# A change to a kernel

A Trainium2 kernel in Tile. Each change is traced through the code before it is run; then its result is given, and at the end why.

## The inputs

From the reference program:

~~~python
D_MODEL = 1024
BATCH = 1
SEQ = 256
DEPTH = 1
MEM_LEN = 256
D_MIX = D_MODEL
D_RWKV = D_MIX // 2
D_CONV = D_MIX - D_RWKV
RWKV_HEAD = 64
RWKV_HEADS = D_RWKV // RWKV_HEAD
CONV_WIDTH = 31
DECAY_LORA = 64
AAA_LORA = 64
MV_LORA = 32
GATE_LORA = 128
XA_HEADS = 4
XA_HEAD_DIM = D_MODEL // XA_HEADS
D_FF = -(-8 * D_MODEL // (3 * 256)) * 256
RMS_EPS = 1e-6
LN_EPS = 1e-5
GN_EPS = 64e-5
DECAY_SCALE = math.exp(-0.5)
N_RWKV_COLS = 3 * D_RWKV + DECAY_LORA + AAA_LORA + GATE_LORA
N_IN_FIRST = 2 * D_CONV + N_RWKV_COLS
N_IN_REST = N_IN_FIRST + MV_LORA
DEPTH_2 = 2
N_MIXERS = 2
N_A_LAYERS = (DEPTH_2 + N_MIXERS - 1) // N_MIXERS
N_B_LAYERS = DEPTH_2 // N_MIXERS
ATTN_HEAD_DIM = 128
ATTN_HEADS = D_MODEL // ATTN_HEAD_DIM
MOBA_BLOCK = 256
MOBA_TOPK = 3
Q_CHUNK = 128
ROPE_THETA = 10000.0
SSM_EXPAND = 2
SSM_D_INNER = SSM_EXPAND * D_MODEL
SSM_HEAD_DIM = 64
SSM_HEADS = SSM_D_INNER // SSM_HEAD_DIM
SSM_GROUPS = 8
SSM_HEADS_PER_GROUP = SSM_HEADS // SSM_GROUPS
def setup_inputs(seed=0):
    out = dict(first_inputs(seed))
    for name, value in second_inputs(seed + 1).items():
        if name != "x":
            out[name + "_2"] = value
    return out
def setup_inputs(seed=0):
    import zlib
    import numpy as np
    out = dict(_drawn_inputs(seed))
    spreads = {}
    factors = {'conv_ln_b': 3.551,
     'k_k': 7.281,
     'lnx_b': 4.956,
     'ffn1_norm_2': 3.38,
     'ffn2_norm_2': 3.835,
     'attn_q_norm_2': 8.0,
     'attn_k_norm_2': 8.0,
     'ssm_conv_b_2': 4.496,
     'ssm_norm_2': 8.103}
    for name, (base, spread) in spreads.items():
        noise = np.random.default_rng([zlib.crc32(name.encode()), seed]).standard_normal(out[name].shape)
        drawn = base * np.exp(spread * noise) if base else spread * noise
        out[name] = __import__('jax').numpy.asarray(drawn.astype(out[name].dtype))
    for name, factor in factors.items():
        out[name] = (out[name] * factor).astype(out[name].dtype)
    return out
~~~

## The kernel

This version passes the check below. Parts that the changes do not touch are left out, as marked.

~~~python
import math
from contextlib import ExitStack
import numpy as np
import concourse.bass as bass
import concourse.tile as tile
from concourse import mybir
F32 = mybir.dt.float32
F32R = mybir.dt.float32r
I32 = mybir.dt.int32
AF = mybir.ActivationFunctionType
ALU = mybir.AluOpType
AX = mybir.AxisListType
PSUM = bass.MemoryType.PSUM
ADD, SUB, MUL, MAX, MIN, POW = ALU.add, ALU.subtract, ALU.mult, ALU.max, ALU.min, ALU.pow
# ... lines 15 to 49 left out
    same = (p // 64) == (f // 64)
# ... lines 51 to 70 left out
def bmid(ap, n):
    return ap.unsqueeze(1).broadcast_to([ap.shape[0], n, ap.shape[1]])
def blast(ap, n):
    s = list(ap.shape)
    return ap.unsqueeze(len(s)).broadcast_to(s + [n])
# ... lines 76 to 79 left out
def _build(ctx, nc, tc, a):
    def mkpool(n, b, **k):
        return ctx.enter_context(tc.tile_pool(name=n, bufs=b, **k))
    cp = mkpool("cp", 1)
    praw = mkpool("praw", 2)
    pw = mkpool("pw", 4)
    p8 = mkpool("p8", 7)
    pr8 = mkpool("pr8", 1)
# ... lines 88 to 91 left out
    psb = mkpool("psb", 4, space=PSUM)
    mixing = ExitStack()
    psa = mixing.enter_context(tc.tile_pool(name="psu", bufs=3, space=PSUM))
    psf = mixing.enter_context(tc.tile_pool(name="psf", bufs=1, space=PSUM))
    V, S, G, PE = nc.vector, nc.scalar, nc.gpsimd, nc.tensor
# ... lines 97 to 106 left out
    def small(n):
        return pt.tile([128, n], F32, name="sm", tag="sm")
    def bank(pool=psb):
        return pool.tile([128, 2, 256], F32, name="bk", tag="bk" if pool is psb else "acc")
# ... lines 111 to 119 left out
    raw0 = praw.tile([128, 2048], F32, name="raw")
# ... lines 121 to 139 left out
    def rw(n, w):
        return row[:, ROW[n] - 512:ROW[n] - 512 + w]
# ... lines 142 to 145 left out
    def unit(src, wide=False, ahead=False, eng=None):
        nunit[0] += 1
        if wide and nunit[0] % 3 == 0:
            r = pr8.tile([128, 2048], F32, name="raw8")
        else:
            r = praw.tile([128, 2048], F32, name="raw")
        nc.sync.dma_start(r, src)
        if ahead:
            h = p8.tile([128, 2048], F32R, name="wh8", tag="s8")
            l = p8.tile([128, 2048], F32R, name="wl8", tag="s8")
            for i in range(2):
                c = slice(i * 1024, i * 1024 + 1024)
                S.copy(h[:, c], r[:, c])
                V.tensor_tensor(l[:, c], r[:, c], f(h[:, c]), SUB)
            return [h[:, 0:1024], h[:, 1024:2048]], [l[:, 0:1024], l[:, 1024:2048]]
        hs, ls = [], []
        for i in range(2):
            c = slice(i * 1024, i * 1024 + 1024)
            h = pw.tile([128, 1024], F32R, name="wh")
            S.copy(h, r[:, c])
            l = pw.tile([128, 1024], F32R, name="wl")
            (eng or V).tensor_tensor(l, r[:, c], f(h), SUB)
            hs.append(h)
            ls.append(l)
        return hs, ls
    class Unit(list):
        def __init__(self, src, ahead=False, eng=None):
            super().__init__(([], []))
            self.src, self.ahead, self.eng, self.n, self.dead = src, ahead, eng or V, 0, set()
        def load(self):
            nunit[0] += 1
            p, n = (pr8, "raw8") if nunit[0] % 3 == 0 else (praw, "raw")
            self.raw = p.tile([128, 2048], F32, name=n)
            nc.sync.dma_start(self.raw, self.src)
        def cast(self):
            c = slice(self.n * 1024, self.n * 1024 + 1024)
            if self.ahead:
                if self.n == 0:
                    self.t = p8.tile([128, 2048], F32R, name="wh8", tag="s8"), p8.tile([128, 2048], F32R, name="wl8", tag="s8")
                h, l = (t[:, c] for t in self.t)
            else:
                h, l = pw.tile([128, 1024], F32R, name="wh"), pw.tile([128, 1024], F32R, name="wl")
            S.copy(h, self.raw[:, c])
            self.eng.tensor_tensor(l, self.raw[:, c], f(h), SUB)
            self[0].append(h)
# ... lines 191 to 206 stand in the diff
            if Plan.ahead:
                return False
            Plan.ahead = 1
        elif not u.ahead:
            if Plan.live == 4:
                return False
            Plan.live += 1
        load_more()
        u.cast()
        if u.n == 2:
            Plan.at += 1
            load_more()
        return True
    def need(u, i):
        while isinstance(u, Unit) and u.n <= i:
            assert feed()
    def done(u, i):
        if isinstance(u, Unit) and i not in u.dead:
            u.dead.add(i)
            if not u.ahead:
                Plan.live -= 1
# ... lines 228 to 236 stand in the diff
        mm(bk[:, m], h[:, sl], xh[:, k], k == 0 and m == 0, False)
        mm(bk[:, m], h[:, sl], xl[:, k], False, False)
        mm(bk[:, m], l[:, sl], xh[:, k], False, k == last)
    def lin_pair(bks, us, xh, xl, k, last=7):
        for u in us:
            need(u, k // 4)
            if k % 4 == 3:
                done(u, k // 4)
        for lo_ in (False, True):
            for bk, (h, l) in zip(bks, us):
                h, l = h[k // 4], l[k // 4]
                for m in range(2):
                    sl = slice(k % 4 * 256 + m * 128, k % 4 * 256 + m * 128 + 128)
                    if lo_:
                        mm(bk[:, m], h[:, sl], xl[:, k], False, k == last)
                    else:
                        mm(bk[:, m], h[:, sl], xh[:, k], k == 0 and m == 0, False)
                        mm(bk[:, m], l[:, sl], xh[:, k], False, False)
    def linF(u, xh, xl, pool=None):
        bk = bank(pool or psb)
        for k in range(8):
            for m in range(2):
# ... lines 259 to 267 stand in the diff
            t = slice(m * 128, m * 128 + 128)
            mm(bk[:, m], xh[:, k, t], h[:, sl], k == 0 and m == 0, False)
            mm(bk[:, m], xl[:, k, t], h[:, sl], False, False)
            mm(bk[:, m], xh[:, k, t], l[:, sl], False, k == 7)
    def new_acc():
        return [bank(psa) for _ in range(4)]
    def flat(bk):
        return bk.rearrange("p a b -> p (a b)")
    def wide_step(bks, us, xh, xl, k, halves=(0, 1)):
        u, i = us[k // 4], k % 4 // 2
        need(u, i)
        if k % 2 and halves[-1]:
            done(u, i)
# ... lines 281 to 283 left out
        for th in halves:
# ... lines 285 to 288 left out
            mm(o, xl[:, k, t], h, False, k == 7)
    def down_part(acc, u, hh, hl, th, o, k, first, last):
        t, c = slice(th * 128, th * 128 + 128), slice(o * 512, o * 512 + 512)
        need(u, k)
        if th and o:
            done(u, k)
        h, l = u[0][k][:, c], u[1][k][:, c]
        bk = flat(acc[2 * th + o])
        mm(bk, hh[:, k, t], h, first and k == 0, False)
        mm(bk, hh[:, k, t], l, False, False)
        mm(bk, hl[:, k, t], h, False, last and k == 1)
# ... lines 300 to 317 stand in the diff
                    down_part(acc, v, hh, hl, th, o, k, False, True)
                fin.done(th, o)
                if th and o == 0 and fin.post is not None:
# ... lines 321 to 328 stand in the diff
        for k in range(2):
            for th in range(2):
                for o in range(2):
                    down_part(acc, u, hh, hl, th, o, k, first, False)
                    n += 1
                    if n % every == 0:
                        yield
    def run(g):
        for _ in g:
            pass
    def split(src, tag="f", hi=None, lo=None):
        hh = s2(tag, F32R) if hi is None else hi
        S.copy(hh, src)
        hl = s2(tag, F32R) if lo is None else lo
        V.tensor_tensor(hl, src, f(hh), SUB)
        return hh, hl
    def colsum(sqs, pool=psb):
        bk = bank(pool)
# ... lines 347 to 357 left out
        bk = bank(pool)
# ... lines 359 to 363 left out
    def sumsq(srcs, tag="n"):
        acc = None
        for j, src in enumerate(srcs):
# ... lines 367 to 372 left out
            acc = sq
    class Pre:
        def __init__(self, gname, gi=0):
            self.sq, self.g = [], (gname, gi)
        def step(self, j, src):
# ... lines 378 to 380 left out
            for m in range(2):
                k = 2 * j + m
                S.mul(self.xh[:, k], src[:, m], pc(gname, gi + k))
                V.scalar_tensor_tensor(self.xl[:, k], src[:, m], pc(gname, gi + k), f(self.xh[:, k]), MUL, SUB)
            sq = s2("n")
            S.activation(sq, src, AF.Square)
            if len(self.sq) == 1 and j < 3:
                G.tensor_tensor(sq, self.sq.pop(), sq, ADD)
            self.sq.append(sq)
        def r(self, pool=psb):
            return rstd(colsum(self.sq, pool), 1.0 / 1024, 1e-6)
    class PreT:
        def __init__(self, gname, gi=0):
            self.g, self.xh, self.ss = (gname, gi), None, small(4)
        def square(self, th, o, src):
            sq = s2("n")
            S.activation(flat(sq), src, AF.Square, accum_out=self.ss[:, 2 * th + o:2 * th + o + 1])
        def turn(self, xt, th, q):
            if self.xh is None:
                self.xh, self.xl = s8(F32R), s8(F32R)
            bk = flat(bank())
            for i in range(4):
                k = 4 * q + i
                PE.transpose(bk[:, i * 128:i * 128 + 128], xt[:, th, k * 128:k * 128 + 128], ident)
# ... lines 405 to 415 stand in the diff
            V.tensor_tensor(v, p[:, :, 0], p[:, :, 1], ADD)
            return rstd(v, 1.0 / 1024, 1e-6)
    class Fin:
        def __init__(self, xt, acc, nxt, post=None):
            self.xt, self.acc, self.nxt = xt, acc, nxt
            self.late = []
            if post is not None:
                self.gb = [flat(pcv.tile([128, 2, 256], F32, name="cv")) for _ in range(2)]
                for o in range(2):
                    nc.sync.dma_start(self.gb[o], a[post][o * 512:o * 512 + 512].partition_broadcast(128))
            self.post = post
# ... lines 427 to 432 stand in the diff
            if th:
                self.late.append(lambda: self.turn(1, o))
        def update(self, th, o):
            xt, c = self.xt, slice(o * 512, o * 512 + 512)
            x, y = xt[:, th, c], flat(self.acc[2 * th + o])
            if self.post is None:
                V.tensor_tensor(x, x, y, ADD)
                if self.nxt is None:
                    nc.sync.dma_start(a["out"][:, th, c], x)
                return
            if o == 0:
                self.ss = small(2)
            sq = s2("n")
            S.activation(flat(sq), y, AF.Square, accum_out=self.ss[:, o:o + 1])
            if o == 0:
                return
# ... lines 449 to 454 stand in the diff
                t = flat(s2())
                V.scalar_tensor_tensor(t, y, r, self.gb[o], MUL, MUL)
                V.tensor_tensor(x, x, t, ADD)
    def quads(xt):
        return [xt[:, 2 * j:2 * j + 2] for j in range(4)]
    def advance(gens):
        for g in list(gens):
            if next(g, "end") == "end":
                gens.remove(g)
    def lockstep(gens, fill=(), later=(), pace=1):
        gens, fill = list(gens), list(fill)
        while gens or fill:
            advance(gens)
            advance(fill)
            for _ in range(pace):
                advance(later)
    def seq(*gens):
        for g in gens:
            yield from g
    def weave(fill, chains):
# ... lines 475 to 486 stand in the diff
                    left.append((s, i, g))
                    continue
                w = next(g, "end")
                if w != "end":
# ... lines 491 to 498 stand in the diff
        for k in range(8):
            if transposed:
                linT_step(out[0], u, xh, xl, k)
            else:
                for m in range(2):
                    lin_step(out[0], u, xh, xl, k, m)
            if k % every == every - 1:
                yield
    def wide(us, out, late=(), halves=False):
        us, late = us(), list(late)
        out.extend((bank(psa), bank(psa)))
        if halves:
            for th in range(2):
                for k in range(8):
                    wide_step(out, us, xh, xl, k, (th,))
                    if k % 2:
                        if late:
                            late.pop(0)()
                        yield
            return
        for k in range(8):
            wide_step(out, us, xh, xl, k)
            yield
    load_consts("id", idt)
    nc.sync.dma_start(pk[:, 16:NPK], a["pk"][:, 16:NPK])
    pre = Pre("g0")
    pre.xh, pre.xl = xh, xl = s8(F32R), s8(F32R)
# ... lines 526 to 544 left out
    pre.sq = [pre.sq[3], pre.sq[1]]
# ... lines 546 to 548 left out
    wz = s2("c").rearrange("p a b -> p (a b)")
# ... lines 550 to 558 left out
    def mix(bk, mu0, tag="f", eng=G):
# ... lines 560 to 585 left out
    y_r = [None, None]
# ... lines 587 to 589 left out
        bk = bank(psa)
# ... lines 591 to 605 left out
        bk = bank(psf)
# ... lines 607 to 619 left out
        bk = bank(psf)
# ... lines 621 to 623 left out
        S.activation(sq, sq, AF.Exp, scale=-0.5)
# ... lines 625 to 639 left out
        bk = bank(psf)
# ... lines 641 to 652 left out
        V.tensor_tensor(bl.rearrange(p3, i=2), bb[:, :, 0:128], ps.rearrange(p3, i=2), MUL)
        G.tensor_tensor(kl.rearrange(p3, i=2), kp[:, :, 0:128], ps.rearrange(p3, i=2), MUL)
# ... lines 655 to 694 left out
    def chain(i):
# ... lines 696 to 710 left out
        bx = q4(bank())
# ... lines 712 to 717 left out
        for lv in range(6):
# ... lines 719 to 726 left out
            bx = q4(bank())
# ... lines 728 to 733 left out
            bx = h4(bank())
# ... lines 735 to 739 left out
            bx = h4(bank())
# ... lines 741 to 745 left out
        bx = q4(bank())
# ... lines 747 to 767 left out
        by = q4(bank())
# ... lines 769 to 795 left out
    hs = pr8.tile([128, 2048], F32, name="raw8")
    hp = hs[:, 0:1144].rearrange("p (i t) -> p i t", i=4)
    y_c = []
    def conv_units():
        G.memset(hp[:, :, 0:30], 0.0)
        held = []
# ... lines 802 to 826 left out
        bk = bank(psf)
# ... lines 828 to 874 left out
    def mem_v_unit(j, u, pool, late):
        mh_, ml_, rbm, rm = kv["x"]
        bk = bank(pool)
        for k in range(8):
            linT_step(bk, u, mh_, ml_, k)
            if k > 5:
                late.pop(0)()
        for h in range(2):
            S.mul(kv["v"][:, h, j * 256:j * 256 + 256], bk[:, h], rm[:, h:h + 1])
    acc = []
    def wout_units():
        acc.extend([bank(psa), bank(psa), bank(psa), bank(psf)])
        for j, y in enumerate([y_r[0], y_c[0]]):
            hl = split(y)
            yield from down_steps(acc, unit(a["wout"][2 - 2 * j]), lambda: hl, j == 0, 1)
    def consts():
        nc.sync.dma_start(wz, a["wz_"])
        load_consts("rw", p8.tile([128, 2048], F32, name="crw", tag="s8"))
# ... lines 893 to 896 left out
    PE_ONLY = {mybir.EngineType.PE}
    fill = [*mixes(0), *conv_units(), *mixes(1), mem_k(), mem_v(), wout_units()]
    with tc.manual_schedule(engines=PE_ONLY):
        weave(fill, [(9, consts()), (28, seq(front(0), back(0))), (24, mem_norm()), (59, chain(0)),
                     (59 + 7, chain(1)), (57, conv_taps()), (93, bonus(0)), (83, seq(front(1), bonus(1))),
                     (96, back(1)), (96 + 7, chain(2)), (96 + 7 + 8, chain(3))])
    km, vmf = kv["k"], kv["v"]
    xt = s8().rearrange("p a b -> p (a b)").rearrange("p (h d) -> p h d", h=2)
# ... lines 905 to 910 stand in the diff
        gu, dn = [g(0)], []
        for c in range(11):
            if c:
                dn.append(d(c - 1))
# ... lines 915 to 950 stand in the diff
        V.scalar_tensor_tensor(mx, mx, -1.0, scale_ap, MUL, MUL)
        P = s2("o")
        sm = small(2)
# ... lines 954 to 960 stand in the diff
        return P
    xh, xl = nxt.xh, nxt.xl
    oh = [None] * 4
    qb = [[] for _ in range(4)]
    r16 = small(2)
    def first_heads():
# ... lines 967 to 973 stand in the diff
    def mem_head(h):
        q = s2("c")
        S.copy(q, qb[h][0])
        yield 1
        bk = bank()
# ... lines 979 to 986 stand in the diff
                PE.transpose(bk[:, m, t * 128:t * 128 + 128], Pn[:, t, m * 128:m * 128 + 128], ident)
        Pt = s2("w")
        S.copy(Pt, bk)
        yield 3
        bk = bank()
        for d in range(2):
            for m in range(2):
                c = h * 256 + d * 128
# ... lines 995 to 1002 stand in the diff
        posf = small(2)
        V.tensor_copy(posf, pos)
# ... lines 1005 to 1009 left out
        def reduce_angle(x, period):
# ... lines 1011 to 1019 left out
            V.tensor_scalar(n, x, float(np.float32(1.0 / period)), MAGIC, MUL, ADD)
            n2 = s1()[:, 0:128]
            V.tensor_scalar(n2, n, MAGIC, None, SUB)
            for c in parts:
                y = s1()[:, 0:128]
# ... lines 1025 to 1035 stand in the diff
        S.activation(sn[:, 0:128], rr, AF.Sin)
        ab = s1()[:, 0:128]
        V.scalar_tensor_tensor(ab, rr, -1.0, rr, MUL, MAX)
# ... lines 1039 to 1047 stand in the diff
            for h in range(2):
                V.tensor_tensor(cg[:, h].rearrange("p (q t) -> p q t", q=2), bmid(sn[:, 128 + h * 64:192 + h * 64], 2), gv, MUL)
                V.tensor_tensor(sg_[:, h].rearrange("p (q t) -> p q t", q=2), bmid(sn[:, h * 64:h * 64 + 64], 2), gv, MUL)
            rope[n] = (cg, sg_)
# ... lines 1052 to 1059 stand in the diff
        late = dict(zip((1, 3) if before.post is None else (5, 7), before.late))
        xh, xl = pre.xh, pre.xl
        r = ru = None
        ts = {}
        last = []
        gu, dn = units
        def evict(c, b, th):
# ... lines 1067 to 1069 left out
            S.activation(t, b[:, 0], AF.Silu, scale=r[:, th:th + 1])
            V.scalar_tensor_tensor(t, b[:, 1], ru[:, th:th + 1], t, MUL, MUL)
        def turned(c):
# ... lines 1073 to 1076 left out
            return split(bk, "f")
        def turned_last(th):
            if not last:
                last.extend((s2("f", F32R), s2("f", F32R)))
# ... lines 1081 to 1085 left out
        for c in range(11):
            us = gu[c]
            b = bank(), bank()
            if c in (0, 10):
                for th in range(2):
# ... lines 1091 to 1099 left out
                    if c == 0 and th == 0:
                        r = pre.r()
                        ru = r
                        if post is None:
                            ru = small(2)
                            V.tensor_scalar(ru, r, 0.5, None, MUL)
                    if c and th:
                        feed()
                        feed()
                    evict(c, b[th], th)
            else:
                for k in range(8):
                    feed()
                    wide_step(b, us, xh, xl, k)
# ... lines 1114 to 1117 left out
            if 0 < c < 10:
                for _ in down_steps(acc, dn[c - 1], lambda: hl, c == 1):
                    feed()
        fin = Fin(xt, acc, nxt, post)
        def last_but_one(th):
# ... lines 1123 to 1135 stand in the diff
    xh, xl = nx.xh, nx.xl
    late_ = list(fin.late)
    def norms():
        r = nx.r()
        r2 = small(2)
        V.tensor_tensor(r2, r, r, MUL)
        norm.extend((r, r2))
# ... lines 1143 to 1148 left out
    def rope_norm(bks, n):
        with tc.high_priority():
            r, r2 = norm
            ss = small(8)
            s4 = ss.rearrange("p (h q) -> p h q", h=2)
            for h, bk in enumerate(bks):
# ... lines 1155 to 1177 left out
        bk = bank()
# ... lines 1179 to 1186 left out
    def pair(j):
# ... lines 1188 to 1190 left out
        yield from rope_norm(qk[j], both)
        qn, kn = both
        yield E0
# ... lines 1194 to 1196 left out
        yield E1
        sms = []
        for e in range(2):
# ... lines 1200 to 1203 left out
            V.tensor_tensor(sm[:, 0:384], bf[:, 0:384], C("cmask"), ADD)
            mx = small(2)
            V.tensor_reduce(mx[:, 0:1], sm[:, 0:128], AX.X, MAX)
            V.tensor_reduce(mx[:, 1:2], sm[:, 128:384], AX.X, MAX)
            V.tensor_scalar(mx, mx, -SC, None, MUL)
# ... lines 1209 to 1220 stand in the diff
                PE.transpose(bf[:, t * 128:t * 128 + 128], sms[e][:, t * 128:t * 128 + 128], ident)
            S.copy(sms[e][:, 0:384], bf[:, 0:384])
            PTs[2 * j + e] = sms[e]
            yield 1
    vb = [[] for _ in range(2)]
    vT = s8().rearrange("p (h c) t -> p h (c t)", h=2)
    def weigh(j):
        if j % 2 == 0:
            for h in range(2):
                S.mul(vT[:, h, j * 256:j * 256 + 512], flat(vb[j // 2][h]), norm[0][:, h:h + 1])
        yield 7 + j % 2 if j // 2 else 3 + j % 2
        bk = bank()
        for e in range(2):
            PT = PTs[2 * j + e]
            c = j * 256 + e * 128
            mm(bk[:, e], vT[:, 0, c:c + 128], PT[:, 0:256], e == 0, False)
# ... lines 1237 to 1257 stand in the diff
    V.tensor_scalar(na, na, -1.0, None, MUL)
    ohr = cp.tile([128, 32], F32R, name="ohr")
    V.tensor_copy(ohr, C("oneh"))
    for t in fin.late:
        t()
    xh, xl = nx.xh, nx.xl
    sv = {}
    bc = [[] for _ in range(8)]
    def first_units():
# ... lines 1267 to 1273 stand in the diff
    def steps():
        r = sv["r"]
# ... lines 1276 to 1283 left out
        sv["rb"] = rb
        yield 2
        bk = bank()
        for k in range(8):
            o = bk[0:32, 0]
            mm(o, dh[:, k], xh[:, k], k == 0, False)
            mm(o, dh[:, k], xl[:, k], False, False)
            mm(o, dl[:, k], xh[:, k], False, k == 7)
        dtF = s1()
        S.copy(dtF[0:32], bk[0:32, 0])
        yield 2
# ... lines 1295 to 1331 stand in the diff
        mm(bk[:, 0, 64:96], C("suf"), adt[:, 0:32], False, True)
        acT = sv["acT"] = cp.tile([128, 64], F32, name="acT")
        S.copy(acT, bk[:, 0, 0:64])
        dec0 = sv["dec0"] = cp.tile([128, 32], F32, name="dec0")
        S.activation(dec0, bk[:, 0, 64:96], AF.Exp)
        eac1 = sv["eac1"] = cp.tile([128, 32], F32, name="eac1")
        S.activation(eac1, bk[:, 0, 32:64], AF.Exp)
        bk = bank()
        for c in range(2):
            mm(bk[0:32, 0, c * 128:c * 128 + 128], adt[:, c * 32:c * 32 + 32], C("cum"), c == 0, True)
        ahl = sv["ahl"] = cp.tile([128, 256], F32R, name="ahl")
# ... lines 1343 to 1346 left out
        dth = cp.tile([128, 64], F32, name="dth")
        V.tensor_scalar(dth, dt, 0.5, None, MUL)
        dhf = sv["dhf"] = cp.tile([128, 32], F32, name="dhf")
        V.tensor_scalar(dhf, rw("d", 32), 0.5, None, MUL)
        rh = sv["rh"] = cp.tile([128, 2], F32, name="rh")
        V.tensor_scalar(rh, r, 0.5, None, MUL)
        rq = sv["rq"] = cp.tile([128, 2], F32, name="rq")
        V.tensor_tensor(rq, rh, rh, MUL)
        V.tensor_scalar(rq, rq, 1.0 / 256, None, MUL)
        sv["dtv"] = dth.rearrange("p (c h) -> p c h", c=2)
    def conv_unit(bk, t0):
        pb = s2raw()[:, 0:518].rearrange("p (m t) -> p m t", m=2)
        G.memset(pb[:, :, 0:3], 0.0)
        V.tensor_tensor(pb[:, :, 3:259], bk, bmid(sv["rb"], 2), MUL)
# ... lines 1361 to 1386 stand in the diff
            for e in range(2):
                hd = 4 * g + 2 * pr + e
                mm(ba[:, e], ohr[:, hd:hd + 1].broadcast_to([128, 128]), ahl, e == 0, True)
            M = s2()
            for e in range(2):
                hd = 4 * g + 2 * pr + e
                for c in range(2):
                    cs = slice(c * 128, c * 128 + 128)
                    S.activation(M[:, e, cs], ba[:, e, cs], AF.Relu, bias=acT[:, c * 32 + hd:c * 32 + hd + 1], scale=-1.0)
# ... lines 1396 to 1403 stand in the diff
        CB = s2("o")
# ... lines 1405 to 1418 stand in the diff
                PE.transpose(bk[:, c, i * 128:i * 128 + 128], xs[:, i, c * 128:c * 128 + 128], ident)
        b4 = bk.rearrange("p c (h d) -> p c h d", h=4)
        xd = s2()
# ... lines 1422 to 1436 stand in the diff
                hd = 2 * pr + e
                for c in range(2):
                    lw = Ms[pr][:, e, c * 128:c * 128 + 128]
# ... lines 1440 to 1442 left out
                    else:
                        byf = by[c].rearrange("p h d -> p (h d)")
# ... lines 1445 to 1451 stand in the diff
        V.tensor_tensor(y4[:, 1], y4[:, 1], xe, ADD)
        V.tensor_tensor(y, y, zs, MUL)
# ... lines 1454 to 1468 stand in the diff
                PE.transpose(bk[:, i, c * 128:c * 128 + 128], y[:, c, i * 128:i * 128 + 128], ident)
        if g < 4:
            hh, hl = (t[:, 2 * g:2 * g + 2] for t in ybig)
        else:
            hh, hl = s2("f", F32R), s2("f", F32R)
        for i in range(2):
# ... lines 1475 to 1494 stand in the diff
    def ta(w):
        n = w.shape[1] // 256
# ... lines 1497 to 1570 left out
~~~

## The check

Each version is built for the chip and then run in the instruction-level simulator with its race detector on. The run must end, and the outputs must be finite and agree with the reference within bounds. A version can fail by a data race, a semaphore race, a deadlock, NaN or inf, wrong values, a read of memory that it has not written, or a refusal by the build. The simulator fills memory that was never written with NaN and refuses most reads of bytes that still belong to an earlier tile. Tile gives a tile its slot at its first write; tiles of one tag take their slots in the order in which the code first writes them, while other ready work may be reordered; a deadlock over slots is found when the kernel is built.

## Change 1, to the kernel above

~~~diff
--- before.py
+++ after.py
@@ -191,16 +191,24 @@
             self[1].append(l)
             self.n += 1
     class Plan:
-        units, at, loaded, live, ahead = [], 0, 0, 0, 0
+        units, at, loaded, live, ahead, end = [], 0, 0, 0, 0, 0
     def U(*args, **kw):
         Plan.units.append(Unit(*args, **kw))
         return Plan.units[-1]
+    def started(us):
+        out = []
+        for u in us:
+            out.append(Unit(None))
+            out[-1][:] = u
+            out[-1].n = 2
+        Plan.live, Plan.ahead = 2 * len(us), 0
+        return out
     def load_more():
-        while Plan.loaded < min(len(Plan.units), Plan.at + 3):
+        while Plan.loaded < min(Plan.end, Plan.at + 3):
             Plan.units[Plan.loaded].load()
             Plan.loaded += 1
     def feed():
-        if Plan.at == len(Plan.units):
+        if Plan.at == Plan.end:
             return False
         u = Plan.units[Plan.at]
         if u.ahead and u.n == 0:
@@ -228,9 +236,6 @@
             elif len(u.dead) == 2:
                 Plan.ahead = 0
     def lin_step(bk, u, xh, xl, k, m, last=7):
-        need(u, k // 4)
-        if m and k % 4 == 3:
-            done(u, k // 4)
         h, l = u
         h, l = h[k // 4], l[k // 4]
         sl = slice(k % 4 * 256 + m * 128, k % 4 * 256 + m * 128 + 128)
@@ -259,9 +264,6 @@
                 lin_step(bk, u, xh, xl, k, m)
         return bk
     def linT_step(bk, u, xh, xl, k):
-        need(u, k // 4)
-        if k % 4 == 3:
-            done(u, k // 4)
         h, l = u[0][k // 4], u[1][k // 4]
         sl = slice(k % 4 * 256, k % 4 * 256 + 256)
         for m in range(2):
@@ -300,18 +302,16 @@
     def down_two(acc, u, yu, v, yv, fin):
         for th in range(2):
             hh, hl = yu(th)
-            if th:
-                feed()
             for o in range(2):
+                if not th:
+                    feed()
                 for k in range(2):
                     down_part(acc, u, hh, hl, th, o, k, False, False)
-                if not th:
-                    feed()
-            yield False
             if th and fin.post is None:
                 fin.turn(0, 0)
                 fin.turn(0, 1)
                 feed()
+                fin.squares(0)
             hh, hl = yv(th)
             for o in range(2):
                 for k in range(2):
@@ -321,8 +321,10 @@
                     fin.turn(0, 0)
                     fin.turn(0, 1)
                     feed()
-                yield False
-        feed()
+                    fin.squares(0)
+        if fin.post is None:
+            feed()
+        fin.squares(1)
     def down_steps(acc, u, yf, first, every=2):
         hh, hl = yf()
         n = 0
@@ -405,11 +407,11 @@
             t = slice(th * 128, th * 128 + 128)
             gname, gi = self.g
             with tc.high_priority():
-                for i in range(4):
-                    k, b = 4 * q + i, bk[:, i * 128:i * 128 + 128]
+                ks = [(4 * q + i, bk[:, i * 128:i * 128 + 128]) for i in range(4)]
+                for k, b in ks:
                     S.mul(self.xh[:, k, t], b, pc(gname, gi + k))
+                for k, b in ks:
                     V.scalar_tensor_tensor(self.xl[:, k, t], b, pc(gname, gi + k), f(self.xh[:, k, t]), MUL, SUB)
-            self.square(th, q, xt[:, th, q * 512:q * 512 + 512])
         def r(self):
             v = small(2)
             p = self.ss.rearrange("p (h o) -> p h o", o=2)
@@ -427,6 +429,10 @@
         def turn(self, th, q):
             if self.nxt is not None:
                 self.nxt.turn(self.xt, th, q)
+        def squares(self, th):
+            if self.nxt is not None:
+                for o in range(2):
+                    self.nxt.square(th, o, self.xt[:, th, o * 512:o * 512 + 512])
         def done(self, th, o):
             with tc.high_priority():
                 self.update(th, o)
@@ -449,6 +455,7 @@
             v = small(1)
             V.tensor_tensor(v, self.ss[:, 0:1], self.ss[:, 1:2], ADD)
             r = rstd(v, 1.0 / 1024, 1e-6, n=1)
+            feed()
             for o in range(2):
                 c = slice(o * 512, o * 512 + 512)
                 x, y = xt[:, th, c], flat(self.acc[2 * th + o])
@@ -475,12 +482,10 @@
         due, n = [(s, i, g) for i, (s, g) in enumerate(chains)], 0
         fill = list(fill)
         while due or fill:
-            w = next(fill[0], "end") if fill else False
-            if w == "end":
+            if fill and next(fill[0], "end") == "end":
                 fill.pop(0)
                 if fill:
                     continue
-                w = False
             left = []
             for s, i, g in due:
                 if s > n:
@@ -491,8 +496,6 @@
                     left.append((n + (w or 1), i, g))
             due = left
             n += 1
-            if w is not False:
-                feed()
     def pieces(u, out, transposed=False, every=2):
         u = u()
         out.append(bank(psa))
@@ -905,6 +908,21 @@
     S.dma_start(xt, a["x"])
     order = tc.manual_schedule(engines=PE_ONLY)
     order.__enter__()
+    yc = split(y_c[1])
+    yl = split(y_r[1])
+    u, v = unit(a["wout"][1]), unit(a["wout"][3])
+    um = unit(a["wkv"][7])
+    uq = unit(a["wq"][0]), unit(a["wq"][1])
+    nxt = PreT("g2")
+    fin = Fin(xt, acc, nxt, "g1r")
+    down_two(acc, u, lambda th: yc, v, lambda th: yl, fin)
+    mem_v_unit(3, um, psb, fin.late)
+    mixing.close()
+    psa = mkpool("psa", 4, space=PSUM)
+    def outs_of(n, l, get, acc):
+        acc.extend(new_acc())
+        for g in range(l - 2):
+            yield from down_steps(acc, unit(a[n][g], True), lambda: get[g], g == 0)
     def plan_ffn(wgu, wd, l):
         g = lambda c: (U(a[wgu][l * 22 + 2 * c], ahead=True), U(a[wgu][l * 22 + 2 * c + 1]))
         d = lambda c: U(a[wd][l * 11 + c])
@@ -915,36 +933,22 @@
             if c < 10:
                 gu.append(g(c + 1))
         return gu, dn + [d(10)]
-    uq = [U(a["wq"][i]) for i in range(4)]
-    uo = [U(a["wo"][i]) for i in range(4)]
     uf = [plan_ffn("wgu", "wdn", 0), plan_ffn("f1gu", "f1d", 0)]
-    uqk = [(U(a["wqk"][2 * j], ahead=True), U(a["wqk"][2 * j + 1])) for j in range(4)]
-    uv = [(U(a["wv"][2 * j]), U(a["wv"][2 * j + 1])) for j in range(2)]
-    uao = [U(a["wao"][i]) for i in range(4)]
+    uqk = U(a["wqk"][0], ahead=True), U(a["wqk"][1])
     uf += [plan_ffn("f2gu", "f2d", 0), plan_ffn("f1gu", "f1d", 1)]
-    ubc = [U(a["wxbc"][8 + i], ahead=i == 0, eng=(V, G)[i > 1 and i % 2]) for i in range(8)]
-    uxz = [(U(a["wxbc"][g]), U(a["wz"][g], eng=G)) for g in range(8)]
-    uso = [U(a["wso"][i]) for i in range(8)]
+    ubc = U(a["wxbc"][8], ahead=True), U(a["wxbc"][9])
     uf.append(plan_ffn("f2gu", "f2d", 1))
-    yc = split(y_c[1])
-    yl = split(y_r[1])
-    u, v = unit(a["wout"][1]), unit(a["wout"][3])
-    um = unit(a["wkv"][7])
-    nxt = PreT("g2")
-    fin = Fin(xt, acc, nxt, "g1r")
-    run(down_two(acc, u, lambda th: yc, v, lambda th: yl, fin))
-    mem_v_unit(3, um, psb, fin.late)
-    mixing.close()
-    psa = mkpool("psa", 4, space=PSUM)
-    rest = tc.manual_schedule(engines={mybir.EngineType.Activation, mybir.EngineType.DVE, mybir.EngineType.Pool})
-    rest.__enter__()
-    def outs_of(us, get, fins, nxt, post, acc):
-        acc.extend(new_acc())
-        l = len(us)
-        for g in range(l - 2):
-            yield from down_steps(acc, us[g], lambda: get[g], g == 0)
-        fins.append(Fin(xt, acc, nxt, post))
-        yield from down_two(acc, us[l - 2], lambda th: get[l - 2], us[l - 1], lambda th: get[l - 1], fins[0])
+    IN_ORDER = {mybir.EngineType.Activation, mybir.EngineType.DVE}
+    def stretch(n, l, get, acc, nxt, post, layers, until):
+        u, v = unit(a[n][l - 2], True), unit(a[n][l - 1], True)
+        with tc.manual_schedule(engines=IN_ORDER):
+            u, v = started((u, v))
+            Plan.end = 1 + max(i for i, w in enumerate(Plan.units) if any(w is v for v in until))
+            fin = Fin(xt, acc, nxt, post)
+            down_two(acc, u, lambda th: get[l - 2], v, lambda th: get[l - 1], fin)
+            for units, nx, po in layers:
+                fin = ffn(units, fin.nxt, fin, nx and PreT(*nx), po)
+        return fin
     def softmax_T(bk, scale_ap):
         mx = small(2)
         V.tensor_reduce(mx, bk, AX.X, MAX)
@@ -954,7 +958,6 @@
         for h in range(2):
             S.activation(P[:, h], bk[:, h], AF.Exp, bias=mx[:, h:h + 1], scale=scale_ap[:, h:h + 1],
                          accum_out=sm[:, h:h + 1])
-        yield 1
         V.reciprocal(sm, sm)
         for h in range(2):
             V.tensor_scalar(P[:, h], P[:, h], sm[:, h:h + 1], None, MUL)
@@ -967,7 +970,7 @@
         qb[0].append(bank())
         qb[1].append(bank())
         for k in range(8):
-            lin_pair((qb[0][0], qb[1][0]), uq[:2], xh, xl, k)
+            lin_pair((qb[0][0], qb[1][0]), uq, xh, xl, k)
             if k == 7:
                 V.tensor_scalar(r16, nxt.r(), 1.0 / 16, None, MUL)
             yield
@@ -979,8 +982,8 @@
         for t in range(2):
             for k in range(2):
                 mm(bk[:, t], q[:, k, t * 128:t * 128 + 128], km[:, 2 * h + k], t == 0 and k == 0, k == 1)
-        Pn = yield from softmax_T(bk, r16)
-        yield 1
+        Pn = softmax_T(bk, r16)
+        yield 2
         bk = bank()
         for t in range(2):
             for m in range(2):
@@ -995,8 +998,6 @@
                 mm(bk[:, d], vmf[:, m, c:c + 128], Pt[:, m], d == 0 and m == 0, m == 1)
         oh[h] = split(bk)
     acc = []
-    nxt2 = PreT("g4")
-    fins = []
     rope = {}
     def rope_tables():
         load_consts("at", s2("y").rearrange("p a b -> p (a b)"))
@@ -1025,11 +1026,8 @@
                 V.scalar_tensor_tensor(y, n2, -c, x, MUL, ADD)
                 x = y
             return x
-        yield
         ang = reduce_angle(ang, 2 * math.pi * 4096.0)
-        yield
         ang = reduce_angle(ang, 2 * math.pi)
-        yield
         rr = s1()[:, 0:128]
         V.tensor_scalar(rr, ang, math.pi, -math.pi, MIN, MAX)
         sn = s1("k")
@@ -1039,9 +1037,7 @@
         ab2 = s1()[:, 0:128]
         V.tensor_scalar(ab2, ab, -1.0, math.pi / 2, MUL, ADD)
         S.activation(sn[:, 128:256], ab2, AF.Sin)
-        yield
         for n in ("qn", "kn"):
-            yield
             cg = s1("v").rearrange("p (h t) -> p h t", h=2)
             sg_ = s1("v").rearrange("p (h t) -> p h t", h=2)
             gv = rw(n, 128).rearrange("p (q t) -> p q t", q=2)
@@ -1052,8 +1048,8 @@
         yield
     fill = [first_heads()]
     for h in (2, 3):
-        fill.append(pieces(lambda h=h: uq[h], qb[h]))
-    fill.append(outs_of(uo, oh, fins, nxt2, "g3r", acc))
+        fill.append(pieces(lambda h=h: unit(a["wq"][h], True), qb[h]))
+    fill.append(outs_of("wo", 4, oh, acc))
     weave(fill, [(8, mem_head(0)), (9, mem_head(1)), (11, mem_head(2)), (15, mem_head(3)), (16, rope_tables())])
     def ffn(units, pre, before, nxt, post=None):
         acc = new_acc()
@@ -1123,13 +1119,10 @@
             if th:
                 turned_last(1)
             return hl
-        run(down_two(acc, dn[9], last_but_one, dn[10], lambda th: last, fin))
+        down_two(acc, dn[9], last_but_one, dn[10], lambda th: last, fin)
         return fin
-    pre, fin = nxt2, fins[0]
-    nx = PreT("f1", 0)
-    fin = ffn(uf[0], pre, fin, nx, "g5r")
-    pre, nx = nx, PreT("mx", 0)
-    fin = ffn(uf[1], pre, fin, nx)
+    fin = stretch("wo", 4, oh, acc, PreT("g4"), "g3r", [(uf[0], ("f1", 0), "g5r"), (uf[1], ("mx", 0), None)], uqk)
+    nx = fin.nxt
     xh, xl = nx.xh, nx.xl
     qk = [[] for _ in range(4)]
     norm = []
@@ -1209,12 +1202,11 @@
             su = small(2)
             S.activation(sm[:, 0:128], sm[:, 0:128], AF.Exp, bias=mx[:, 0:1], scale=SC, accum_out=su[:, 0:1])
             S.activation(sm[:, 128:384], sm[:, 128:384], AF.Exp, bias=mx[:, 1:2], scale=SC, accum_out=su[:, 1:2])
-            yield 1
             V.reciprocal(su, su)
             S.mul(sm[:, 0:128], sm[:, 0:128], su[:, 0:1])
             S.mul(sm[:, 128:384], sm[:, 128:384], su[:, 1:2])
             sms.append(sm)
-        yield E2
+            yield E2 if e else 1
         for e in range(2):
             bf = bank().rearrange("p a b -> p (a b)")
             for t in range(3):
@@ -1237,21 +1229,17 @@
             mm(bk[:, e, 128:256], vT[:, 1, c:c + 128], PT[:, 256:384], False, True)
         ao[j] = split(bk, "o")
     ao = [None] * 4
-    acc, fins = [], []
-    nx2 = PreT("f2", 0)
-    fill = [wide(lambda: uqk[0], qk[0], late_, True)]
+    acc = []
+    fill = [wide(lambda: uqk, qk[0], late_, True)]
     for j in range(1, 4):
-        fill.append(wide(lambda j=j: uqk[j], qk[j]))
+        fill.append(wide(lambda j=j: (unit(a["wqk"][2 * j], True, ahead=True), unit(a["wqk"][2 * j + 1], True)), qk[j]))
     for j in range(2):
-        fill.append(wide(lambda j=j: uv[j], vb[j]))
-    fill.append(outs_of(uao, ao, fins, nx2, None, acc))
-    E0, E1, E2 = 7, 2, 4
+        fill.append(wide(lambda j=j: (unit(a["wv"][2 * j], True), unit(a["wv"][2 * j + 1], True)), vb[j]))
+    fill.append(outs_of("wao", 4, ao, acc))
+    E0, E1, E2 = 7, 3, 7
     weave(fill, [(8 * j + 8, pair(j)) for j in range(4)] + [(39 + 8 * (j // 2), weigh(j)) for j in range(4)])
-    pre, fin = nx2, fins[0]
-    nx = PreT("f1", 8)
-    fin = ffn(uf[2], pre, fin, nx)
-    pre, nx = nx, PreT("mx", 8)
-    fin = ffn(uf[3], pre, fin, nx)
+    fin = stretch("wao", 4, ao, acc, PreT("f2", 0), None, [(uf[2], ("f1", 8), None), (uf[3], ("mx", 8), None)], ubc)
+    nx = fin.nxt
     load_consts("ss", s2("y").rearrange("p a b -> p (a b)"))
     na = cp.tile([128, 32], F32, name="na")
     S.activation(na, rw("alog", 32), AF.Exp)
@@ -1267,7 +1255,7 @@
         bc[0].append(bank(psa))
         bc[1].append(bank(psa))
         for k in range(8):
-            lin_pair([b[0] for b in bc[0:2]], ubc[:2], xh, xl, k)
+            lin_pair([b[0] for b in bc[0:2]], ubc, xh, xl, k)
             if k == 7:
                 sv["r"] = nx.r()
             yield
@@ -1295,37 +1283,36 @@
         bk = bank()
         for m in range(2):
             PE.transpose(bk[:, 0, m * 32:m * 32 + 32], dtF[0:32, m * 128:m * 128 + 128], ident[0:32, 0:32])
-        with tc.high_priority():
-            pre = small(64)
-            for m in range(2):
-                V.scalar_tensor_tensor(pre[:, m * 32:m * 32 + 32], bk[:, 0, m * 32:m * 32 + 32], r[:, m:m + 1], rw("dtb", 32), MUL, ADD)
-            ab = small(64)
-            V.scalar_tensor_tensor(ab, pre, -1.0, pre, MUL, MIN)
-            ue = small(64)
-            S.activation(ue, ab, AF.Exp)
-            de = small(64)
-            V.tensor_scalar(de, ue, 2.0, None, ADD)
-            rd = small(64)
-            V.reciprocal(rd, de)
-            ss = small(64)
-            V.tensor_tensor(ss, ue, rd, MUL)
-            s2q = small(64)
-            V.tensor_tensor(s2q, ss, ss, MUL)
+        pre = small(64)
+        for m in range(2):
+            V.scalar_tensor_tensor(pre[:, m * 32:m * 32 + 32], bk[:, 0, m * 32:m * 32 + 32], r[:, m:m + 1], rw("dtb", 32), MUL, ADD)
+        ab = small(64)
+        V.scalar_tensor_tensor(ab, pre, -1.0, pre, MUL, MIN)
+        ue = small(64)
+        S.activation(ue, ab, AF.Exp)
+        de = small(64)
+        V.tensor_scalar(de, ue, 2.0, None, ADD)
+        rd = small(64)
+        V.reciprocal(rd, de)
+        ss = small(64)
+        V.tensor_tensor(ss, ue, rd, MUL)
+        s2q = small(64)
+        V.tensor_tensor(s2q, ss, ss, MUL)
+        acc_p = small(64)
+        V.tensor_scalar(acc_p, s2q, 1.0 / 15, 1.0 / 13, MUL, ADD)
+        for cf in (11, 9, 7, 5, 3, 1):
+            t1 = small(64)
+            V.tensor_tensor(t1, acc_p, s2q, MUL)
             acc_p = small(64)
-            V.tensor_scalar(acc_p, s2q, 1.0 / 15, 1.0 / 13, MUL, ADD)
-            for cf in (11, 9, 7, 5, 3, 1):
-                t1 = small(64)
-                V.tensor_tensor(t1, acc_p, s2q, MUL)
-                acc_p = small(64)
-                V.tensor_scalar(acc_p, t1, 1.0 / cf, None, ADD)
-            t1 = small(64)
-            V.tensor_tensor(t1, acc_p, ss, MUL)
-            t2 = small(64)
-            V.tensor_scalar(t2, pre, 0.0, None, MAX)
-            dt = sv["dt"] = cp.tile([128, 64], F32, name="dt")
-            V.scalar_tensor_tensor(dt, t1, 2.0, t2, MUL, ADD)
-            adt = cp.tile([128, 64], F32, name="adt")
-            V.tensor_tensor(adt.rearrange("p (c h) -> p c h", c=2), dt.rearrange("p (c h) -> p c h", c=2), bmid(na, 2), MUL)
+            V.tensor_scalar(acc_p, t1, 1.0 / cf, None, ADD)
+        t1 = small(64)
+        V.tensor_tensor(t1, acc_p, ss, MUL)
+        t2 = small(64)
+        V.tensor_scalar(t2, pre, 0.0, None, MAX)
+        dt = sv["dt"] = cp.tile([128, 64], F32, name="dt")
+        V.scalar_tensor_tensor(dt, t1, 2.0, t2, MUL, ADD)
+        adt = cp.tile([128, 64], F32, name="adt")
+        V.tensor_tensor(adt.rearrange("p (c h) -> p c h", c=2), dt.rearrange("p (c h) -> p c h", c=2), bmid(na, 2), MUL)
         yield 14
         bk = bank()
         mm(bk[:, 0, 0:64], C("cum"), adt, True, True)
@@ -1361,26 +1348,25 @@
         cur = s2()
         for m in range(2):
             S.activation(cur[:, m], pb[:, m, 0:256], AF.Identity, bias=pc("sb", t0 + m), scale=pc("sw", (t0 + m) * 4))
-        yield 1
-        for j in range(1, 4):
-            for m in range(2):
+            for j in range(1, 4):
                 tap(cur[:, m], pb[:, m, j:j + 256], pc("sw", (t0 + m) * 4 + j))
         return cur
     Bt, Ct = s8(), s8()
     def states(i):
         t = Ct if i // 4 else Bt
         j = i % 4
-        cur = yield from conv_unit(bc[i][0], 16 + 2 * i)
+        S.activation(t[:, 2 * j:2 * j + 2], conv_unit(bc[i][0], 16 + 2 * i), AF.Silu)
         yield 1
-        S.activation(t[:, 2 * j:2 * j + 2], cur, AF.Silu)
     yo = [None] * 8
     ybig = [s8(F32R), s8(F32R)]
     def group(g):
         dec0, eac1, acT, ahl, dhf, rh, rq, dtv = (sv[n] for n in ("dec0", "eac1", "acT", "ahl", "dhf", "rh", "rq", "dtv"))
         hs = slice(4 * g, 4 * g + 4)
-        xs = yield from conv_unit(bx[g][0], 2 * g)
+        xs = conv_unit(bx[g][0], 2 * g)
         th = s2("n")
         S.activation(th, xs, AF.Tanh, scale=0.5)
+        V.scalar_tensor_tensor(xs, th, 1.0, xs, ADD, MUL)
+        yield 1
         Ms = []
         for pr in range(2):
             ba = bank()
@@ -1396,8 +1382,6 @@
             S.activation(M, M, AF.Exp, scale=-1.0)
             Ms.append(M)
             yield 1
-            if pr == 0:
-                V.scalar_tensor_tensor(xs, th, 1.0, xs, ADD, MUL)
         bf = bank().rearrange("p a b -> p (a b)")
         mm(bf[:, 0:256], Bt[:, g, 0:128], Ct[:, g], True, True)
         mm(bf[:, 256:384], Bt[:, g, 128:256], Ct[:, g, 128:256], False, True)
@@ -1405,14 +1389,14 @@
         V.tensor_tensor(CB[:, 0, 0:128], bf[:, 0:128], C("cum"), MUL)
         V.tensor_tensor(CB[:, 0, 128:256], bf[:, 256:384], C("cum"), MUL)
         S.copy(CB[:, 1, 0:128], bf[:, 128:256])
-        yield 1
+        for M in Ms:
+            V.tensor_tensor(M, M, bmid(CB[:, 0], 2), MUL)
+        yield D0
         bz = bzs[g][0]
         zs = s2("c")
         for c in range(2):
             S.activation(zs[:, c], bz[:, c], AF.Tanh, scale=rh[:, c:c + 1])
-        for M in Ms:
-            V.tensor_tensor(M, M, bmid(CB[:, 0], 2), MUL)
-        yield 1
+        V.scalar_tensor_tensor(zs, zs, 1.0, bz, ADD, MUL)
         bk = bank()
         for c in range(2):
             for i in range(2):
@@ -1422,15 +1406,13 @@
         xd4 = xd.rearrange("p c (h d) -> p c h d", h=4)
         y = s2("f")
         y4 = y.rearrange("p c (h d) -> p c h d", h=4)
-        V.scalar_tensor_tensor(zs, zs, 1.0, bz, ADD, MUL)
         for c in range(2):
             V.tensor_tensor(xd4[:, c], b4[:, c], blast(dtv[:, c, hs], 64), MUL)
+            V.tensor_tensor(y4[:, c], b4[:, c], blast(dhf[:, hs], 64), MUL)
         xe = s1("v").rearrange("p (h d) -> p h d", h=4)
         G.tensor_tensor(xe, xd4[:, 0], blast(dec0[:, hs], 64), MUL)
-        for c in range(2):
-            V.tensor_tensor(y4[:, c], b4[:, c], blast(dhf[:, hs], 64), MUL)
         xdf = xd.rearrange("p c d -> p (c d)")
-        yield 2
+        yield D1
         by = [q4(bank()), q4(bank())]
         for pr in range(2):
             for e in range(2):
@@ -1445,7 +1427,6 @@
                         mm(byf[:, hd * 128 - 64:hd * 128 + 64], lw, xdf[:, o - 64:o + 64], False, True)
         bo = bank()
         mm(bo[:, 0], CB[:, 1, 0:128], xe.rearrange("p h d -> p (h d)"), True, True)
-        yield 1
         for c in range(2):
             V.tensor_tensor(y4[:, c], by[c][:, :, 0:64], y4[:, c], ADD)
         V.tensor_tensor(xe, bo[:, 0].rearrange("p (h d) -> p h d", h=4), blast(eac1[:, hs], 64), MUL)
@@ -1454,15 +1435,13 @@
         rs = small(2)
         for c in range(2):
             S.activation(zs[:, c], y[:, c], AF.Square, accum_out=rs[:, c:c + 1])
-        yield 1
         V.tensor_tensor(rs, rs, rq, MUL)
         V.tensor_scalar(rs, rs, 1e-6, None, ADD)
         G.tensor_tensor(rs, rs, mh[:, 0:2], POW)
         G.tensor_tensor(rs, rs, rh, MUL)
-        yield 2
         for c in range(2):
             S.mul(y[:, c], y[:, c], rs[:, c:c + 1])
-        yield 1
+        yield D2
         bk = bank()
         for i in range(2):
             for c in range(2):
@@ -1475,20 +1454,19 @@
             S.mul(hh[:, i], bk[:, i], pc("sn", 2 * g + i))
             V.scalar_tensor_tensor(hl[:, i], bk[:, i], pc("sn", 2 * g + i), f(hh[:, i]), MUL, SUB)
         yo[g] = (hh, hl)
+    D0, D1, D2 = 2, 6, 11
     bx, bzs = [[] for _ in range(8)], [[] for _ in range(8)]
     fill = [first_units()]
     for i in range(2, 8):
-        fill.append(pieces(lambda i=i: ubc[i], bc[i]))
+        fill.append(pieces(lambda i=i: unit(a["wxbc"][8 + i], True, eng=(V, G)[i % 2]), bc[i]))
     for g in range(8):
-        fill.append(pieces(lambda g=g: uxz[g][0], bx[g]))
-        fill.append(pieces(lambda g=g: uxz[g][1], bzs[g], True))
-    acc_, fins = [], []
-    nx2 = PreT("f2", 8)
-    fill.append(outs_of(uso, yo, fins, nx2, None, acc_))
+        fill.append(pieces(lambda g=g: unit(a["wxbc"][g], True), bx[g]))
+        fill.append(pieces(lambda g=g: unit(a["wz"][g], True, eng=G), bzs[g], True))
+    acc_ = []
+    fill.append(outs_of("wso", 8, yo, acc_))
     weave(fill, [(8, steps()), (11, states(0)), (11, states(1))] + [(3 + 4 * i, states(i)) for i in range(2, 8)] +
           [(35 + 8 * g, group(g)) for g in range(8)])
-    ffn(uf[4], nx2, fins[0], None)
-    rest.__exit__(None, None, None)
+    stretch("wso", 8, yo, acc_, PreT("f2", 8), None, [(uf[4], None, None)], uf[4][1])
     order.__exit__(None, None, None)
 def lay_out(inp):
     g = {k: np.asarray(v) for k, v in inp.items()}
~~~

### Trace

1. The hunks in order.
- `Plan.end`, `started`, `load_more` and `feed`: bookkeeping over raw, wh/wl and s8 tiles.
- `lin_step`, `linT_step`: `need`/`done` dropped.
- `down_two`: a plain function now, with feeds moved and `fin.squares` added.
- `PreT.turn` loses its square; `Fin.squares` is new; `update` gains a `feed()`.
- `weave`: no feed.
- `uq` and most later units outside the ffn layers come from `unit()`.
- `outs_of` keeps only the first l-2 units; `stretch` does the last two plus the ffn layers under in-order ACT and DVE.
- `softmax_T` and `conv_unit` lose their yields; `rope_tables`, `pair`, `steps` and `group` get new delays.

2. Names. `started` writes `out[-1][:] = u`, so `Unit(None)` becomes [hs, ls] with n = 2, and `u[0][k]` in `down_part` works. `need` finds n = 2, and `load`, called only on `Plan.units`, never meets src None. `Plan.end` starts at 0, so in the first `down_two` `Plan.at == Plan.end` returns False and nothing is cast. `fins`, `nxt2` and `nx2` have no printed reader left. `ffn` is defined before the first `stretch` call. `softmax_T` and `conv_unit` hold no yield any more, and their callers dropped `yield from`. This closes.

3. Who still passes a Unit to `lin_step` or `linT_step`? `pieces` gets `unit(...)` tuples in every call, and `mem_v_unit` gets `um`, a tuple. The planned `uqk` goes through `wide_step` and `ubc` through `lin_pair`; both keep `need` and `done`. `uq` in `lin_pair` is a pair of tuples, which `need` ignores. No half is read uncast.

4. Plan order: uf0, uf1, uqk, uf2, uf3, ubc, uf4. Stretch 1 has `until` = uqk, so end lies just after uqk[1]. The first `wide` needs every half of both, so at reaches end. Stretch 2 raises end, and `feed` calls `load_more()` before `u.cast()`, so a raw tile exists. The last `until` is `uf[4][1]`, whose d(10) is the last planned unit.

5. wh/wl slots: `pw` has 4. The two started units hold 4 halves, and `Plan.live` = 4. At th=0 the feeds at o=0 and o=1 cast the ahead unit into s8. The feed inside `update(0, 1)` meets a non-ahead unit at live 4 and returns False. At th=1, o=1 `done(u,0)` and `done(u,1)` bring live to 2, and their matmuls are emitted inside those same calls. The feed after `turn(0,1)` then reuses a slot whose last reader already precedes it. For that slot, in-order ACT waits for earlier PE work. For an ffn tail, d9 and d10 make at most 4 live halves, so `assert feed()` has room.

6. The first part has five `unit` calls, 10 halves over 4 slots. um waits for u, uq[0] for v, uq[1] for um. PE runs `down_two`, `mem_v_unit`, then `first_heads`, the same order. ACT and DVE are not held in order there, so a blocked cast does not stop `update` or the turns. No cycle.

7. s8 slots: 7. Stretch 1 at th=0: xt, km and vmf if they sit in s8 (their allocation is left out), g2's xh/xl and two ahead tiles, 7 at most. g4's xh/xl come at th=1, when g2's and km are dead. Weave 2: xt, xh, xl, two ahead pairs = 7; vT comes at trip 39, after the qk units. Weave 3: xt, xh, xl, Bt, Ct and ybig's 2 = 7, with ubc's pair dead after trip 7. Stretch 3's ahead pair follows the death of xh/xl. It fits.

8. Squares. `nxt.r()` reads four columns of `ss`. `squares(0)` runs once in each branch (post None, or post set at th=1, o=0), after `done(0,1)` updated row 0. `squares(1)` ends `down_two`, after `done(1,1)`. All four columns are written before any `r()`. With nxt None it does nothing. `late` holds two turns, matching the two pops in `mem_v_unit`.

9. Weave 1 by trip: `first_heads` 0-7, pieces 8-11 and 12-15, `outs_of` from 16. `mem_head(0)` runs at 8, 9, 11, 14, so oh[0] exists by 16. `mem_head(1)` ends at 15, before 20. `mem_head(2)` at 11 and `mem_head(3)` at 15 start just after their k=7 matmuls. oh[2] and oh[3] are read only after the weave drains. qb[2] and qb[3] leave psa by trip 15, before the four accumulators.

10. Weave 2: `outs_of` starts at 48. `weigh(0)` starts at 39, just as vb[0] completes, and sets ao[0] at 42. Does `pair(3)` finish before `weigh(3)` at 55? It starts at 32, then 7 + 1 + 3 + 1 + 7 gives 51, and 52 for the second PT, plus rope_norm's own yields. Those are left out; up to 3 fit. For pair 1: 36 plus the same count against 43. The printed lines do not contradict this.

11. Weave 3: states(i) for i from 2 on start at 3+4i, the trip on which bc[i] finishes; `rb` is set at trip 9, before 11. Group g starts at 35+8g with bx done; Ms at 36 and 37, CB at 38, bz read at 40 with bzs finished at 39, by at 46, yo at 57+8g. `outs_of` reads yo[g] at 96+4g; for g=5 that is 97 against 116. `adt` and `dec0` come at trip 26, before 35.

12. Does D1 = 6 strain slots? At 45, group g's two Ms and xd live beside group g+1's xs and two Ms: six default-tag s2 tiles, against about four before. If M could not get a slot, ba would hold two of four psb banks while by, by and bo want three at 46. The s2 pool's count is left out, so no shortage is shown. With slots present, the ba banks are released by the Relu activations before then. Tag "f" peaks at 8 (yo4 to yo7), no more than under the old delays.

13. `conv_unit` loops taps per m with the same arithmetic. In `turn`, all hi parts precede the lo parts, each lo still reading its own hi. Tile tracks these dependencies, so free ordering of Pool, ACT and DVE in the weaves opens no race. No new operand puts Pool on PSUM: eng=G subtracts SBUF tiles, and `xe` reads `xd4`.

14. Weighing: no certain fault was found. The riskiest new accesses are the casts made by `feed()` inside in-order `update`, closed by `if Plan.live == 4: return False` and `Plan.live, Plan.ahead = 2 * len(us), 0`. What remains is a slot deadlock at D1 = 6 or a missing PT, both resting on omitted lines. The forecast is a pass.

Verdict before the run: it passes the check (chance of passing: 80 in 100).

### Result

The version passed the check. It also gave the right result on a Trainium2 chip.

## Why change 1 passed

A near version deadlocked:

~~~text
DeadlockException: Deadlock detected!
Tile raw8_6444 (needed by I-6445, InstDMACopy from kernel.py::152) is waiting for a slot of tag 'raw8' (without tag= or offset=, a tile's tag is its name) of pool 'pr8' (bufs=1); all of that tag's slots are held by raw8_6251.
Tile raw_6452 (needed by I-6453, InstDMACopy from kernel.py::152) is waiting for a slot of tag 'raw' (without tag= or offset=, a tile's tag is its name) of pool 'praw' (bufs=2); all of that tag's slots are held by raw_6261, raw_6360.
If the tiles on a line above must be live at the same time, raise bufs= for their tag or give some of them another tag.
  line 1545, in kernel: with tile.TileContext(nc) as tc:
~~~

From that version to this one (the hunks that bear on the fault; one other is left out):

~~~diff
--- before.py
+++ after.py
@@ -192,5 +192,5 @@
             self.n += 1
     class Plan:
-        units, at, loaded, live, ahead, on = [], 0, 0, 0, 0, False
+        units, at, loaded, live, ahead, end = [], 0, 0, 0, 0, 0
     def U(*args, **kw):
         Plan.units.append(Unit(*args, **kw))
@@ -205,9 +205,9 @@
         return out
     def load_more():
-        while Plan.loaded < min(len(Plan.units), Plan.at + 3):
+        while Plan.loaded < min(Plan.end, Plan.at + 3):
             Plan.units[Plan.loaded].load()
             Plan.loaded += 1
     def feed():
-        if not Plan.on or Plan.at == len(Plan.units):
+        if Plan.at == Plan.end:
             return False
         u = Plan.units[Plan.at]
@@ -940,14 +940,13 @@
     uf.append(plan_ffn("f2gu", "f2d", 1))
     IN_ORDER = {mybir.EngineType.Activation, mybir.EngineType.DVE}
-    def stretch(n, l, get, acc, nxt, post, layers):
+    def stretch(n, l, get, acc, nxt, post, layers, until):
         u, v = unit(a[n][l - 2], True), unit(a[n][l - 1], True)
         with tc.manual_schedule(engines=IN_ORDER):
             u, v = started((u, v))
-            Plan.on = True
+            Plan.end = 1 + max(i for i, w in enumerate(Plan.units) if any(w is v for v in until))
             fin = Fin(xt, acc, nxt, post)
             down_two(acc, u, lambda th: get[l - 2], v, lambda th: get[l - 1], fin)
             for units, nx, po in layers:
-                fin = ffn(units, fin.nxt, fin, nx, po)
-            Plan.on = False
+                fin = ffn(units, fin.nxt, fin, nx and PreT(*nx), po)
         return fin
     def softmax_T(bk, scale_ap):
@@ -1123,6 +1122,6 @@
         down_two(acc, dn[9], last_but_one, dn[10], lambda th: last, fin)
         return fin
-    nx = PreT("mx", 0)
-    fin = stretch("wo", 4, oh, acc, PreT("g4"), "g3r", [(uf[0], PreT("f1", 0), "g5r"), (uf[1], nx, None)])
+    fin = stretch("wo", 4, oh, acc, PreT("g4"), "g3r", [(uf[0], ("f1", 0), "g5r"), (uf[1], ("mx", 0), None)], uqk)
+    nx = fin.nxt
     xh, xl = nx.xh, nx.xl
     qk = [[] for _ in range(4)]
@@ -1240,6 +1239,6 @@
     E0, E1, E2 = 7, 3, 7
     weave(fill, [(8 * j + 8, pair(j)) for j in range(4)] + [(39 + 8 * (j // 2), weigh(j)) for j in range(4)])
-    nx = PreT("mx", 8)
-    fin = stretch("wao", 4, ao, acc, PreT("f2", 0), None, [(uf[2], PreT("f1", 8), None), (uf[3], nx, None)])
+    fin = stretch("wao", 4, ao, acc, PreT("f2", 0), None, [(uf[2], ("f1", 8), None), (uf[3], ("mx", 8), None)], ubc)
+    nx = fin.nxt
     load_consts("ss", s2("y").rearrange("p a b -> p (a b)"))
     na = cp.tile([128, 32], F32, name="na")
~~~

The place that could break is the hand-over of `raw` and `raw8` slots between the planned loader and `unit()`. There are three: `praw` has 2 and `pr8` has 1. `Unit.load` writes a raw tile, and only `cast` reads it. `unit()` writes raw tiles of its own in the weaves.

In this version `while Plan.loaded < min(Plan.end, Plan.at + 3)` stops the look-ahead at the last unit of `until`. After the first stretch that is `uqk`, which the feeds inside the stretch cast in full. `ubc` plays that part after the second. So at equals loaded before a later `unit()` in the weave needs a slot.

The near version bounded the look-ahead by `len(Plan.units)`. Any `feed()` near the end of a stretch could load units of the next stretch, and `Plan.on = False` then forbade their casts. The message agrees: two `raw` slots and the one `raw8` slot are all held, while the DMA at kernel.py::152, `nc.sync.dma_start(r, src)` in `unit()`, waits for one. The holders are likely three prefetched planned units; the message names tiles, not units or the stretch. The deciding rule comes from code and message: a slot is freed only after its last reader, here a cast that stood behind the waiting `unit()`.

The trace in hindsight. The forecast was right. Step 4 decided it: end lies just after `uqk[1]`, and at reaches end. It used this only to show that raw tiles exist, and never counted the three raw slots, so the risk that broke the near version was closed without being named. Step 14 called the `Plan.live` test the riskiest place; that test guards `wh`/`wl`.

Step 1 is false in saying that `steps` gets new delays: its hunk only removes `with tc.high_priority():`, and its printed yields are unchanged.

Step 11 is false in "`adt` and `dec0` come at trip 26": `adt` is written before `yield 14`, at trip 13, and `dec0` comes at 27.

Steps 7, 10 and 12 rested partly on left-out lines. The pass settles the slot doubt at D1 = 6 and the missing PT.

To carry over. When a planned prefetcher shares pool slots with direct loads, check that its look-ahead stops at units whose readers come before the next direct load. Pausing only the casts leaves the loaded tiles holding their slots.
